# A change to a kernel

A Trainium2 kernel in raw Bass. Each change is traced through the code before it is run; then its result is given, and at the end why.

## The inputs

From the reference program:

~~~python
D_MODEL = 1024
BATCH = 1
SEQ = 512
DEPTH = 1
DEC_BATCH = 8
DEC_SEQ = 1
PAST_LEN = 2048
PAGE_SIZE = 128
H_A = 4
DK_A = 128
DV_A = 128
W_QK_A = H_A * DK_A
W_V_A = H_A * DV_A
C_CONV = 2 * W_QK_A + W_V_A
CONV_W = 4
CHUNK = 64
H_B = 8
HD_B = 64
W_B = H_B * HD_B
MOBA_BLOCK = 256
MOBA_TOPK = 3
Q_BLOCK = 64
ROPE_THETA = 500000.0
ROT_DIM = HD_B // 4
D_FF = 4 * D_MODEL
EPS = 1e-6
SPLIT_SIZES = (C_CONV, W_V_A, H_A, H_A, W_B, W_B, W_B, D_MODEL, D_MODEL)
N_IN = C_CONV + W_V_A + 2 * H_A + 3 * W_B + 2 * D_MODEL
F32 = jnp.float32
kernel_name = 'hybrid_gated_delta_moba_step'
_drawn_inputs = setup_inputs
def setup_inputs(seed: int = 0) -> dict:
    key = jax.random.key(seed)
    keys = jax.random.split(key, 20)
    n_pages = PAST_LEN // PAGE_SIZE
    n_pool = (DEC_BATCH * n_pages * 5) // 4
    def normal(k, shape, scale):
        return jax.random.normal(k, shape, F32) * scale
    def gain(k, shape):
        return 1.0 + normal(k, shape, 0.02)
    perm = jax.random.permutation(keys[4], n_pool)
    page_table = perm[:DEC_BATCH * n_pages].reshape(DEC_BATCH, n_pages).astype(jnp.int32)
    dt = jnp.exp(jax.random.uniform(keys[9], (DEPTH, H_A), F32, math.log(1e-3), math.log(1e-1)))
    return {
        'x_prompt': normal(keys[0], (BATCH, SEQ, D_MODEL), 1.0),
        'x_sample': normal(keys[1], (DEC_BATCH, DEC_SEQ, D_MODEL), 1.0),
        'cache_k': normal(keys[2], (DEPTH, n_pool, PAGE_SIZE, H_B, HD_B), 1.0),
        'cache_v': normal(keys[3], (DEPTH, n_pool, PAGE_SIZE, H_B, HD_B), 1.0),
        'page_table': page_table,
        'state_delta': normal(keys[5], (DEPTH, DEC_BATCH, H_A, DK_A, DV_A), 0.05),
        'state_conv': normal(keys[6], (DEPTH, DEC_BATCH, CONV_W - 1, C_CONV), 1.0),
        'norm1_w': gain(keys[7], (DEPTH, D_MODEL)),
        'w_in': normal(keys[8], (DEPTH, D_MODEL, N_IN), D_MODEL ** -0.5),
        'conv_w': normal(keys[10], (DEPTH, CONV_W, C_CONV), CONV_W ** -0.5),
        'a_log': jnp.log(jax.random.uniform(keys[11], (DEPTH, H_A), F32, 1.0, 16.0)),
        'dt_bias': dt + jnp.log(-jnp.expm1(-dt)),
        'delta_norm_w': gain(keys[12], (DEPTH, DV_A)),
        'w_proj_a': normal(keys[13], (DEPTH, W_V_A, D_MODEL), W_V_A ** -0.5),
        'w_proj_b': normal(keys[14], (DEPTH, W_B, D_MODEL), W_B ** -0.5),
        'w_out': normal(keys[15], (DEPTH, D_MODEL, D_MODEL), D_MODEL ** -0.5),
        'norm2_w': gain(keys[16], (DEPTH, D_MODEL)),
        'w_up': normal(keys[17], (DEPTH, D_MODEL, D_FF), D_MODEL ** -0.5),
        'w_down': normal(keys[18], (DEPTH, D_FF, D_MODEL), D_FF ** -0.5),
        'norm_f_w': gain(keys[19], (D_MODEL,)),
    }
def setup_inputs(seed=0):
    import zlib
    import numpy as np
    out = dict(_drawn_inputs(seed))
    spreads = {}
    factors = {'delta_norm_w': 65.478,
     'norm2_w': 9.353,
     'norm_f_w': 23.397,
     'cache_k': 4.447,
     'cache_v': 4.073}
    for name, (base, spread) in spreads.items():
        noise = np.random.default_rng([zlib.crc32(name.encode()), seed]).standard_normal(out[name].shape)
        drawn = base * np.exp(spread * noise) if base else spread * noise
        out[name] = jnp.asarray(drawn.astype(out[name].dtype))
    for name, factor in factors.items():
        out[name] = (out[name] * factor).astype(out[name].dtype)
    return out
~~~

## The kernel

This version passes the check below. Parts that the changes do not touch are left out, as marked.

~~~python
from contextlib import ExitStack
import numpy as np
import concourse.bass as bass
from concourse import mybir
ALU = mybir.AluOpType
ACT = mybir.ActivationFunctionType
AX = mybir.AxisListType
F32 = mybir.dt.float32
F32R = mybir.dt.float32r
I32 = mybir.dt.int32
U8 = mybir.dt.uint8
P = 128
# ... lines 13 to 15 left out
NT = SEQ + NS
KT = DM // P
# ... lines 18 to 43 left out
U_GATE = N1
U_MERGE = U_GATE + 16
U_OUT = U_MERGE + 8
U_MLP = U_OUT + 8
NU = U_MLP + 64
K_ID, K_ONE, K_TRI, K_PAST, K_LT8, K_ROPE = 0, 128, 256, 384, 896, 960
K_PAGE = K_ROPE + 5 * ROT
K_PICK = K_PAGE + HB
K_N = K_PICK + 4
LEVELS = 7
TILES = (4, 0, 1, 2, 3)
SPLIT_ORDER = (0, 2, 1, 3, 4, 6, 5, 7)
STAGES = (["sums", "decays", "turn", "products", "start"]
          + [f"{part}{lv}" for lv in range(1, LEVELS) for part in ("left", "right")]
          + ["inverse_k", "new_v", "new_state", "normalise", "turn_out", "keep_out"])
LAG = 4
def delta_order():
    slots = [[(stage, c) for c in range(p, NCH, 2) for stage in STAGES] for p in range(2)]
    n = len(slots[0])
    order = []
    for i in range(n + LAG):
        if i < n:
            order.append(slots[0][i])
        if i >= LAG:
            order.append(slots[1][i - LAG])
    return order
GROUPS = NS * NPAGE // 2
ROUNDS = GROUPS // 2
U_C, U_Z, U_TURN = 13, 25, 7
S_ROWS = 98
NC12, NWOVEN = U_Z - U_C, N1 - U_C
def keys_in_unit(u):
    return 2 if 7 <= u < 12 else 0
# ... lines 77 to 89 stand in the diff
                     ("sm_oms", 13), ("sel_turn", 15), ("sel_red", 16), ("sel2_turn", 17), ("select", 18), ("bias", 20),
# ... lines 91 to 97 stand in the diff
        fill[6 + half].append(("sm_rows", half))
# ... lines 99 to 106 stand in the diff
            if r == 15:
                fill[at + 2].append(("turn_values", 0))
    return fill
R_N1, R_N2, R_CW, R_DN, R_NF, R_N = 0, 8, 16, 64, 65, 73
def constants():
    i = np.arange(P)
    c = np.zeros((P, K_N), np.float32)
    c[:, K_ID:K_ID + P] = np.eye(P)
    c[:, K_ONE:K_ONE + P] = 1.0
    c[:, K_TRI:K_TRI + P] = i[:, None] <= i[None, :]
    c[:, K_PAST + SEQ - P:K_PAST + SEQ] = np.where(i[None, :] <= i[:, None], 0.0, -BIG)
    n = np.arange(8)
    c[:, K_LT8:K_LT8 + 64] = (n[None, :] < n[:, None]).reshape(1, 64)
    inv = np.exp(np.arange(HALF, dtype=np.float32) * np.float32(-2.0 * np.log(500000.0) / ROT))
    pos = np.full((5, P), PAST, np.float32)
    pos[:4] = np.arange(SEQ).reshape(4, P)
    ang = pos.T[:, :, None] * inv
    c[:, K_ROPE:K_PAGE] = np.concatenate([np.cos(ang), np.sin(ang)], -1).reshape(P, 5 * ROT)
    c[:, K_PAGE:K_PICK] = (i // 4 % HB)[:, None] == np.arange(HB)[None, :]
    c[:, K_PICK:] = ((i % 4) ^ (i // 32))[:, None] == np.arange(4)[None, :]
    m = np.zeros((P, LEVELS - 1, P), np.float32)
    for lv in range(LEVELS - 1):
        s = 1 << lv
        low = ((i[:, None] // s) % 2 == 1) & (i[None, :] // s == i[:, None] // s - 1)
        m[:, lv] = low.T if lv else low
    return c, m.reshape(P, (LEVELS - 1) * P)
class Link:
    def __init__(self, eng, sem):
        self.eng, self.sem, self.n = eng, sem, 0
# ... lines 136 to 139 left out
def hybrid_step(nc, const_f, const_m, x_prompt, x_sample, cache_k, cache_v, page_table, state_delta, state_conv,
# ... lines 141 to 148 left out
    with ExitStack() as ctx:
        pos = [16512]
        def at(name, shape, dt=F32, offset=None):
            size = int(np.prod(shape[1:])) * (1 if dt == U8 else 4)
            if offset is None:
                offset = pos[0]
                pos[0] += (size + 31) // 32 * 32
            return nc.alloc_sbuf_tensor_at(name, shape, dt, offset=offset)
# ... lines 157 to 166 left out
        gate_a = at("gate_a", [P, 8, NT], F32, ht_at)
# ... lines 168 to 234 left out
        xn = at("xn", [P, 2, NT], F32, r2 + 16640 + 4096)
        r1 = pos[0]
        ring = at("ring", [P, 4, 2, WB], F32, r1)
        lg = at("lg", [P, NS, HB, NPAGE], F32, r1 + 16384)
        mtv = at("mtv", [P, 4, WB], F32, r1 + 20480)
        cmf = at("cmf", [P, LEVELS - 1, P], F32, r1 + 20480)
        sq_ = [at("sqb0", [P, HA, DA], F32, r1 + 20480), at("sqb1", [P, HA, DA], F32, r1 + 26624)]
        st = at("st", [P, 2, HA, DA], F32, r1 + 22528)
        tm = at("tm", [P, NCH, CC], F32, r1 + 28672)
        xin = at("xin", [P, 5, DM], F32, r1 + 28672)
        wr = at("wr", [R_N, P], F32, r1 + 28672 + 20480)
        yn = at("yn", [P, 5, DM], F32, r1 + 28672 + 20480 + 512)
        state = at("state", [P, NS * HA, DA], F32, r2)
        dbc = at("dbc", [P, DA, NS * HA], F32, r2 + 16640)
        zs = at("zs", [P, 4, NT], F32, r1 + 53248)
        mts = at("mts", [NS, 3 * WB], F32, r1 + 53248)
        mq = at("mq", [P, 2, NT], F32, r1 + 77952)
        scr = at("scr", [3 * NS, CC], F32, r1 + 70144)
        rtmp = at("rtmp", [P, 2, SEQ], F32, r1 + 28672)
        otmp = at("otmp", [NS, WB], F32, r1 + 32768)
        qt = at("qt", [P, 4, SEQ], F32, r1 + 61568)
        kt = at("kt", [P, 4, SEQ], F32, r1 + 69760)
        d0 = r1 + 61568
        qgt = at("qgt", [P, 2, HA, P], F32, d0)
        Dm = at("Dm", [P, 2, HA, P], F32, d0 + 4096)
        Em = at("Em", [P, 2, HA, P], F32, d0 + 8192)
        An = at("An", [P, 2, HA, P], F32, d0 + 12288)
        qkt = at("qkt", [P, 2, HA, P], F32, d0 + 16384)
        sts = at("sts", [P, 4, HA, DA], F32, ht_at + 4 * NT * 4)
        sts6 = at("sts6", [P, HA, DA], F32, rb_at)
# ... lines 265 to 270 stand in the diff
        sgb = at("sgb", [P, NT], F32, r1 + 55328)
        mx_ = at("mx_", [P, NT], F32, r1 + 57408)
        sqh = at("sqh", [P, 2, NT], F32, r1 + 33280)
        ssum = at("ssum", [P, NT], F32, r1 + 37440)
        rel = at("rel", [P, 2, NT], F32, r1 + 39520)
        uu = at("uu", [P, 2, NT], F32, r1 + 43680)
        ys = at("ys", [NS, DM], F32, r1 + 61568)
        assert r1 + 82208 <= 229376, r1 + 82208
        ps = ctx.enter_context(nc.psum_tensor("ps", [P, 8 * 512], F32))
        def bank(b, n=512, rows=P):
            return ps[0:rows, b * 512:b * 512 + n]
        def unit_ps(b):
            return ps[:, b * 1024 + 256:b * 1024 + 256 + NT]
        ident, ones = cf[:, K_ID:K_ID + P], cf[:, K_ONE:K_ONE + P]
        def sem(name):
            return ctx.enter_context(nc.semaphore(name))
        def bc(ap, shape):
            return ap.broadcast_to(shape)
        (c_landed, x_landed0, x_landed1, x_landed2, x_landed3, x_landed4, pt_landed, st_landed, stored, stored_kv,
         stored_cs, ht_kept, ht_landed, id_landed, wr_landed, qb_kept, qb_landed, qb_rest) = [sem(n) for n in (
            "c_landed", "x_landed0", "x_landed1", "x_landed2", "x_landed3", "x_landed4", "pt_landed", "st_landed",
            "stored", "stored_kv", "stored_cs", "ht_kept", "ht_landed", "id_landed", "wr_landed", "qb_kept", "qb_landed", "qb_rest")]
        x_landed = [x_landed0, x_landed1, x_landed2, x_landed3, x_landed4]
        w_landed = [sem(f"w_landed{i}") for i in range(4)]
        kv_landed = [sem(f"kv_landed{i}") for i in range(4)]
        a_own, v_own, g_own = sem("a_own"), sem("v_own"), sem("g_own")
        w_split_hi, w_split_lo, unit_done = sem("w_split_hi"), sem("w_split_lo"), sem("unit_done")
        unit_out = sem("unit_out")
        names = """x_squares eps_set x_roots y_ready y_turned ht_turned ht_out xn_ready xh_out xl_out mq_turned mt_out mts_out vn_out rope_k
            k_prod k_red tap_out conv_out th_out silu_out tm_turned tm_out qk_turned qk_out att_sums att_max att_exp pt_turned
# ... lines 301 to 304 left out
            on_ready on_turned on_gated ona_h_out ona_l_out bd_out sd_out gate_out mix_ready
            mh_out ml_out h_out sq2_out ssum_ready hx_h hx_l rel_out relsq_out uu_ready uh_out ul_out yt_turned
            hw_out h_half sq_half sum_half yf_sums yf_root yf_inv ys_done y_act y_dve v_scaled vb_masked vb_turned att_norm att_turned""".split()
        S = {n: sem(n) for n in names}
# ... lines 309 to 318 left out
        once_at = {name: (engine, i) for engine, steps in once.items() for i, name in enumerate(steps)}
# ... lines 320 to 328 left out
        def w_source(u):
# ... lines 330 to 334 left out
            if u < U_MERGE:
                branch, j = divmod(u - U_GATE, 8)
# ... lines 337 to 343 left out
        def load_unit(eng, u):
            if u >= 4:
                eng.wait_ge(S_lo, u - 3)
            for half, src in enumerate(w_source(u)):
# ... lines 348 to 353 left out
                act.wait_ge(unit_done, base + (u - 1))
            act.activation(w_high[:, u % 2], w_raw[:, s], ACT.Copy).then_inc(S_hi, 1)
        def split_low(dve, u, base=0):
            dve.wait_ge(S_hi, base + (u + 1))
            dve.tensor_tensor(w_low[:, u % 2], w_raw[:, u % 4], w_high[:, u % 2].bitcast(F32),
                              ALU.subtract).then_inc(S_lo, 1)
        def product(pe, u, out, rhs_h, rhs_l, ks=range(KT), before_k=None, first=0, whole=None):
            n, last = whole or len(ks), None
            for i, k in enumerate(ks):
                if before_k is not None:
                    before_k(i)
                for w, x in ((w_high, rhs_h), (w_high, rhs_l), (w_low, rhs_h)):
                    for a, b in ((0, 256), (256, NT)):
                        last = pe.matmul(out[:, a:b], w[:, u % 2, k, :], x[:, i, a:b],
                                         start=(first + i == 0 and w is w_high and x is rhs_h),
                                         stop=(first + i == n - 1 and w is w_low), skip_group_check=True)
            return last
        def out_ps(j):
            return unit_ps((U_OUT + j) % 2 + (2 if j < 2 else 0))
        def score_bank(n, cols=512):
            return bank(4 + n % 2, cols)
        turn_bank, rows_bank = bank(6), bank(7)
        def woven_ps(m):
            return unit_ps((U_C + m) % 2)
        def turned_half(k, half):
            first = 2048 * (1 - half) + 256 * k
            return ps[:, first:first + 256]
        def token_half(ap, half):
            return ap[:, 256 * half:256 * half + 256]
# ... lines 383 to 389 stand in the diff
            return b + 1 + b // 4
        block = ctx.enter_context(nc.Block())
        @block.sync
        def _(sp):
            sp.dma_start(cf[:, 0:P], const_f[:, 0:P]).then_inc(id_landed, 16)
            sp.dma_start(xin[0:NS, 4, :], xs).then_inc(x_landed[4], 16)
            for t in range(4):
                sp.dma_start(xin[:, t, :], xp[t * P:(t + 1) * P, :]).then_inc(x_landed[t], 16)
            load_unit(sp, 0)
            load_unit(sp, 1)
            sp.dma_start(cf[:, P:], const_f[:, P:]).then_inc(c_landed, 16)
            sp.dma_start(cmf[:], const_m.rearrange("p (l c) -> p l c", l=LEVELS - 1)).then_inc(c_landed, 16)
            sp.dma_start(alog[:], bc(a_log, [P, HA])).then_inc(c_landed, 16)
            sp.dma_start(dtb[:], bc(dt_bias, [P, HA])).then_inc(c_landed, 16)
            sp.dma_start(scr[:], state_conv[0].rearrange("b i c -> (b i) c")).then_inc(c_landed, 16)
            load_unit(sp, 2)
            load_unit(sp, 3)
            sp.dma_start(pt[:], page_table.rearrange("b n -> (b n)").rearrange("(o n) -> o n", o=1)).then_inc(pt_landed, 16)
            sp.dma_start(sc_sample[0, :, 0:2, :], state_conv[0, :, 1:3, :]).then_inc(stored, 16)
            sp.wait_ge(pt_landed, 16)
            npool = cache_k.shape[1]
            def keep_queries():
                sp.wait_ge(*done("rope_q"))
                sp.dma_start(qb_dram, mts[:, 0:WB]).then_inc(qb_kept, 16)
                sp.wait_ge(qb_kept, 16)
                for first, last, landed in ((0, 1, qb_landed), (1, NS, qb_rest)):
                    sp.dma_start(qb[:, first:last].rearrange("p b c -> p (b c)"),
                                 bc(qb_dram[first:last].rearrange("(o b) c -> o (b c)", o=1), [P, (last - first) * WB]))\
                        .then_inc(landed, 16)
# ... lines 419 to 443 left out
            for n in range(NA):
                if n and n % 2 == 0 and U_C + 5 + n // 2 < U_GATE + 4:
# ... lines 446 to 509 left out
            for i, (t, half) in enumerate(((3, 0), (3, 512), (1, 0), (1, 512))):
# ... lines 511 to 520 left out
        def _(g):
# ... lines 522 to 593 left out
            behind[KEYS_BEFORE] = U_GATE + 2
# ... lines 595 to 656 left out
        def _(act):
# ... lines 658 to 666 left out
            for i, t in enumerate(TILES):
                n = P if t < 4 else NS
                act.wait_ge(x_landed[t], 16)
                A(junk[0:n, :], xin[0:n, t, :], ACT.Square, scale=DM ** -0.5, accum_out=ss[0:n, t:t + 1])\
# ... lines 671 to 677 left out
            for half in range(2):
                act.wait_ge(S["y_turned"], 3 + 2 * half)
                for i, k in enumerate(SPLIT_ORDER):
                    act.wait_ge(S["xl_out"], KT * half + max(i, 1))
                    A(token_half(xh[:, k], half), turned_half(k, half), ACT.Copy,
                      scale=fw[:, R_N1 + k:R_N1 + k + 1]).then_inc(S["xh_out"], 1)
# ... lines 684 to 702 left out
            m_of = {u: (j if kind == "q" else 4 + j if kind == "k" else 8 + j)
                    for u, (kind, j, _) in enumerate(UNITS1) if kind in "qkv"}
            def head_out(n):
                act.wait_ge(S["qk_turned"], n + 1)
                A((qt if n < 4 else kt)[:, n % 4], bank(7), ACT.Copy, scale=ATT_SCALE if n < 4 else 1.0)\
                    .then_inc(S["qk_out"], 1)
            for u, (kind, j, _) in enumerate(UNITS1[:U_C]):
# ... lines 710 to 729 left out
                else:
                    A(baf[:], unit_ps(u % 2)[0:8, :], ACT.Copy).then_inc(unit_out, 1)
# ... lines 732 to 734 left out
                if u == 7:
                    act.wait_ge(*done("ba_out"))
                    A(beta[:], ba[:, :, 0:HA], ACT.Tanh, scale=0.5).then_inc(*did("sig_out"))
                    link(A(alog[:], alog[:], ACT.Exp))
                    act.wait_ge(*done("sp_in"))
                    link(A(gt[:], gt[:], ACT.Exp, scale=-1.0))
# ... lines 741 to 747 left out
            def conv_taps(m):
# ... lines 749 to 751 left out
                A(cvr[:, m % 2], woven_ps(m)[:, 0:SEQ], ACT.Copy, scale=fw[:, R_CW + 36 + m:R_CW + 37 + m])\
                    .then_inc(S["tap_out"], 1)
                A(tail[:, m], woven_ps(m)[:, SEQ - 3:NT], ACT.Copy).then_inc(unit_out, 1)
            def conv_tanh(m):
                act.wait_ge(S["conv_out"], m + 1)
                act.wait_ge(unit_out, U_C + m + 1)
                A(woven_ps(m)[:, 0:SEQ], cvr[:, m % 2], ACT.Tanh).then_inc(S["th_out"], 1)
            def z_tanh(m):
                act.wait_ge(unit_done, U_C + m + 1)
                A(zs[:, m - NC12], woven_ps(m), ACT.Tanh, scale=0.5).then_inc(unit_out, 1)
# ... lines 762 to 767 left out
            def exp_scores(n):
# ... lines 769 to 774 left out
                A(prob[:, n % 2, 0:N], score_bank(n, N), ACT.Exp, scale=-1.0, bias=nbias[:, n % 3:n % 3 + 1],
# ... lines 776 to 785 left out
            for n in range(NA):
# ... lines 787 to 810 left out
                if n == 26:
                    act.wait_ge(S["bd_out"], 1)
                    A(xp4[:, :, :, 0], cvs[:], ACT.Tanh).then_inc(*did("sm_tanh"))
# ... lines 814 to 821 left out
                        act.wait_ge(S["tm_out"], 8)
                    A(sqc[:].rearrange("p a d -> p (a d)"), tm[:, c, 0:2 * HA * DA], ACT.Square).then_inc(S["sq_out"], 1)
                if n == 3:
                    act.wait_ge(S["mt_out"], 12)
                    act.wait_ge(S["mts_out"], 12)
                    act.dma_start(v_prompt[0, 0].rearrange("(t p) h d -> p t (h d)", p=P), mtv[:])\
                        .then_inc(stored_kv, 16)
                    act.dma_start(v_sample[0].rearrange("b s h d -> (b s) (h d)"), mts[:, 2 * WB:])\
                        .then_inc(stored_kv, 16)
                if h == TURN_AT and q_t >= 1:
                    attention_high(q_t - 1)
            act.wait_ge(*done("sm_sums"))
            A(bank(4, 64), bank(4, 64), ACT.Sqrt, bias=eps[:])
            act.wait_ge(S["sq_red"], NCH)
            A(qks[:], qks[:], ACT.Sqrt, bias=eps[:]).then_inc(*did("ssr_out"))
            A(ss[:, 0:1], eps[:], ACT.Tanh)
            act.wait_ge(S["k_scaled"], 1)
            for i, scaled in ((0, "q_scaled"), (1, "k_scaled")):
                for h in range(HA):
                    part = tm[:, 1, i * 512 + h * DA:i * 512 + (h + 1) * DA]
                    last = A(part, part, ACT.Copy, scale=qks[:, 1, HA * i + h:HA * i + h + 1])
                last.then_inc(S[scaled], 1)
            act.wait_ge(S["pt_turned"], NA)
            act.wait_ge(S["att_pv"], NA)
            act.wait_ge(S["tm_turned"], NC12)
            def gate(n):
                u = U_GATE + n
                if n < 12:
                    load_unit(act, u + 4)
# ... lines 851 to 857 stand in the diff
            def by_head(ap):
                return ap.rearrange("p (h c) -> p h c", h=HA)
            def decays(c):
                p, X = c % 2, by_head(slot_banks(c % 2)[0])
                act.wait_ge(S["gb_sums"], c + 1)
                if c >= 2:
                    act.wait_ge(S["ona_l_out"], c - 1)
                A(glx[:, c, 0:HA], X[:, :, P - 1], ACT.Exp).then_inc(S["dec_in"], 1)
                for h in range(HA):
                    last = A(An[:, p, h], X[:, h], ACT.Abs, scale=-1.0, bias=gc[:, c, h:h + 1])
                last.then_inc(S["dec_in"], 1)
                act.wait_ge(S["dec_in"], 2 * c + 2)
                A(An[:, p], An[:, p], ACT.Exp, scale=-1.0).then_inc(S["dec_n"], 1)
                act.wait_ge(S["dec_n"], c + 1)
                A(glx[:, c, HA:], An[:, p, :, P - 1], ACT.Copy).then_inc(S["gl_out"], 1)
                if c < 2:
                    act.wait_ge(S["q_scaled"], c + 1)
                    for h in range(HA):
                        last = A(sq_[p][:, h], tm[:, c, h * DA:(h + 1) * DA], ACT.Copy, scale=egc[:, c, h:h + 1])
                    last.then_inc(S["qg_scaled"], 1)
            filled = delta_fill()
            for i, (stage, c) in enumerate(delta_order()):
                p, rep = c % 2, c // 2
                lv = int(stage[-1]) if stage[-1].isdigit() else 0
                n_lv = (LEVELS - 1) * rep + lv
                X, Y = (by_head(b) for b in slot_banks(p))
                if stage == "decays":
                    if c != 2:
                        decays(c)
# ... lines 887 to 925 left out
                elif stage == "keep_out":
# ... lines 927 to 930 left out
                    if c == 0:
                        A(ss[:, 0:1], eps[:], ACT.Tanh)
                for what, k in filled[i]:
                    if what == "gate" and k % 4 == 3:
                        gate(k // 4)
                    elif what == "sm_rows":
                        act.wait_ge(*done(f"sm_kv{k}"))
                        act.wait_ge(S["k_prod"], 40)
                        A(srow[:, k], bank(6 + k, 512, S_ROWS), ACT.Copy).then_inc(*did(f"sm_rows{k}"))
                    elif what == "sm_osq":
                        act.wait_ge(*done("sm_dlt"))
                        A(sn[:], so[:], ACT.Square).then_inc(*did("sm_osq"))
                    elif what == "sm_oroot":
                        act.wait_ge(*done("sm_oms"))
                        A(sn[:], sn[:], ACT.Sqrt).then_inc(*did("sm_oroot"))
                    elif what == "sm_oh":
                        act.wait_ge(*done("sm_on"))
                        A(ona_h[:, :, SEQ:NT], sn[:].rearrange("p (h b) -> p h b", h=HA), ACT.Copy).then_inc(*did("sm_oh"))
                    elif what == "lg_exp":
                        act.wait_ge(*done("lg_biased"))
                        A(lg[:], lg[:], ACT.Exp, scale=ATT_SCALE).then_inc(*did("lg_exp"))
                        A(own[:], own[:], ACT.Exp, scale=ATT_SCALE).then_inc(*did("own_exp"))
                    elif what == "tail_out":
                        act.wait_ge(*done(f"tail_turned{k}"))
                        act.wait_ge(S["k_prod"], 24)
                        A(cst[:, 512 * k:512 * k + 512], bank(6, 512, 3 + NS), ACT.Copy).then_inc(*did(f"tail_out{k}"))
                        if k == 2:
                            act.wait_ge(*done("tail_out2"))
                            act.dma_start(sc_prompt[0, 0], cst[0:3, :]).then_inc(stored_cs, 16)
                            act.dma_start(sc_sample[0, :, 2, :], cst[3:3 + NS, :]).then_inc(stored_cs, 16)
# ... lines 961 to 967 stand in the diff
            gate(15)
            for j in range(8):
                split_high(act, U_MERGE + j + 2)
                act.wait_ge(S["mix_ready"], j + 1)
                A(mh[:, j], mx_[:], ACT.Copy, scale=0.5).then_inc(S["mh_out"], 1)
            for j in range(8):
                split_high(act, U_OUT + j + 2)
                act.wait_ge(S["h_out"], j + 1)
                if j >= 2:
                    act.wait_ge(S["ssum_ready"], j - 1)
                A(sqh[:, j % 2], ht[:, j], ACT.Square).then_inc(S["sq2_out"], 1)
                A(xh[:, j], ht[:, j], ACT.Copy, scale=fw[:, R_N2 + j:R_N2 + j + 1]).then_inc(S["hx_h"], 1)
            def mlp(g, last=False):
                for i in range(16):
                    if 1 <= i <= 8:
                        act.wait_ge(S["uu_ready"], g * 8 + i)
                        A(mh[:, i - 1], uu[:, (i - 1) % 2], ACT.Copy).then_inc(S["uh_out"], 1)
                    if not (last and i >= 14):
                        split_high(act, U_MLP + i + 2, g * 16)
                    if i < 8:
                        act.wait_ge(unit_done, g * 16 + (U_MLP + i + 1))
                        A(rel[:, i % 2], unit_ps((U_MLP + i) % 2), ACT.Relu).then_inc(S["rel_out"], 1)
                        act.wait_ge(S["rel_out"], g * 8 + (i + 1))
                        A(rel[:, i % 2], rel[:, i % 2], ACT.Square).then_inc(S["relsq_out"], 1)
                    if last and i >= 8:
                        j = i - 8
                        if j >= 2:
                            act.wait_ge(S["ssum_ready"], 8 + j - 1)
                        if j == 7:
# ... lines 997 to 1003 left out
                        A(hw[:, j], ht[:, j], ACT.Copy, scale=fw[:, R_NF + j:R_NF + j + 1]).then_inc(S["hw_out"], 1)
# ... lines 1005 to 1011 left out
            A(rstd[:, 0:4], ps[:, 1024:1028], ACT.Sqrt, bias=eps[:], scale=1.0 / DM).then_inc(S["yf_root"], 1)
            A(rstd[0:NS, 4:5], ps[0:NS, 1028:1029], ACT.Sqrt, bias=eps[0:NS], scale=1.0 / DM).then_inc(S["yf_root"], 1)
            act.wait_ge(S["yf_inv"], 1)
            for i, (t, turned, first) in enumerate(((0, 2, 0), (2, 4, 1024))):
                act.wait_ge(S["yt_turned"], turned)
                A(yy[:, t], ps[:, first:first + DM], ACT.Copy, scale=rstd[:, t:t + 1]).then_inc(S["y_act"], 1)
# ... lines 1018 to 1020 left out
        def _(v):
            link = Link(v, v_own)
            TT, TS, STT = v.tensor_tensor, v.tensor_scalar, v.scalar_tensor_tensor
            link(v.memset(ba[:], 0.0))
            v.memset(eps[:], EPS).then_inc(S["eps_set"], 1)
            for i, t in enumerate(TILES):
# ... lines 1027 to 1044 left out
            split_low(v, 0)
            for half in range(2):
                for i, k in enumerate(SPLIT_ORDER):
                    v.wait_ge(S["xh_out"], KT * half + i + 2)
                    STT(token_half(xl[:, k], half), turned_half(k, half), fw[:, R_N1 + k:R_N1 + k + 1],
                        token_half(xh[:, k], half).bitcast(F32), ALU.mult, ALU.subtract).then_inc(S["xl_out"], 1)
            split_low(v, 1)
# ... lines 1052 to 1089 left out
            def conv(m):
# ... lines 1091 to 1094 left out
                for back in (1, 2, 3):
                    ins = STT(c[:, back:SEQ], x[:, 0:SEQ - back], w[3 - back], c[:, back:SEQ], ALU.mult, ALU.add)
# ... lines 1097 to 1100 left out
            def conv_silu(m):
                v.wait_ge(S["th_out"], m + 1)
                v.wait_ge(S["conv_out"], m + 1)
                STT(cvr[:, m % 2], woven_ps(m)[:, 0:SEQ], 1.0, cvr[:, m % 2], ALU.add, ALU.mult)\
                    .then_inc(S["silu_out"], 1)
            def z_silu(m):
                v.wait_ge(unit_out, U_C + m + 1)
                STT(zs[:, m - NC12], zs[:, m - NC12], 1.0, woven_ps(m), ALU.add, ALU.mult)\
                    .then_inc(*did(f"z_out{m - NC12}"))
            n_red = 0
            for u, (kind, j, _) in enumerate(UNITS1[:U_C]):
                if u != 4:
                    split_low(v, u + 2)
                if u == 4:
                    v.wait_ge(S["mts_out"], 4)
                    sample_rotate().then_inc(*did("rope_q"))
                    split_low(v, u + 2)
# ... lines 1118 to 1168 left out
            for n in range(NA):
# ... lines 1170 to 1175 left out
                if n % 2 == 0 and n:
# ... lines 1177 to 1180 left out
                    split_low(v, U_C + m + 2)
# ... lines 1182 to 1207 left out
            split_low(v, U_GATE + 1)
# ... lines 1209 to 1241 left out
            def new_gated():
# ... lines 1243 to 1245 left out
                STT(sn[:].rearrange("p (h b) -> p h b", h=HA), so[:].rearrange("p (b h) -> p h b", h=HA),
# ... lines 1247 to 1312 left out
            def keep_values(b):
# ... lines 1314 to 1319 left out
                else:
                    v.wait_ge(S["vb_masked"], masked(b - 1))
                    STT(vb[:], bank(6), pick, vb[:], ALU.mult, ALU.add).then_inc(S["vb_masked"], 1)
# ... lines 1323 to 1331 left out
            for i, (stage, c) in enumerate(delta_order()):
# ... lines 1333 to 1340 left out
                elif stage == "products":
# ... lines 1342 to 1344 left out
                    for h in range(HA):
                        ins = STT(An[:, p, h], Y[:, h], nbeta[:, c, h:h + 1], An[:, p, h],
# ... lines 1347 to 1364 left out
                elif stage == "new_state":
# ... lines 1366 to 1368 left out
                    else:
# ... lines 1370 to 1372 left out
                        for h in range(HA):
                            ins = STT(st[:, (c + 1) % 2, h], st[:, c % 2, h], glx[:, c, h:h + 1],
# ... lines 1375 to 1383 left out
                elif stage == "keep_out":
                    v.wait_ge(S["on_turned"], c + 1)
                    for h in range(HA):
                        ins = STT(An[:, p, h], Y[:, h], fw[:, R_DN:R_DN + 1],
# ... lines 1388 to 1391 left out
                       ALU.subtract).then_inc(S["ona_l_out"], 1)
                for what, n in filled[i]:
                    if what == "key":
                        reduce_keys(KEYS_BEFORE + n, 1)
                    elif what == "low":
                        split_low(v, U_GATE + n)
                    elif what == "sm_prep":
                        new_rows()
                    elif what == "sm_bc":
                        new_factors()
                    elif what == "sm_delta":
                        new_outputs()
                    elif what == "sm_oms":
                        new_means()
                    elif what == "sm_on":
                        new_gated()
                    elif what == "sm_onl":
                        new_low()
                    elif what == "sel_red":
                        reduce_pages()
                    elif what == "select":
                        select_blocks()
                    elif what == "lg_bias":
                        bias_scores()
                    elif what == "row_sums":
                        sum_rows()
                    elif what == "den_out":
                        denominators()
                    elif what == "mask":
# ... lines 1421 to 1430 stand in the diff
            link(v.tensor_copy(o_s[:].rearrange("p c (q b) -> p q c b", q=2), bank(7, 4 * NS).rearrange("p (q c b) -> p q c b", q=2, c=4)))
            v.wait_ge(S["vn_out"], 4)
            for hh in range(2):
                sl = slice(64 * hh, 64 * hh + 64)
                w_own = s3[sl, :].rearrange("p (b c e) -> p c b e", b=NS, e=2)[:, :, :, hh]
                w_den = s4[sl, :].rearrange("p (b c e) -> p c b e", b=NS, e=2)[:, :, :, hh]
                o4 = s5[sl, :].rearrange("p (c b) -> p c b", c=4)
                link(TT(o4, w_own, vnew_s[sl], ALU.mult))
                link(TT(o4, o4, o_s[sl], ALU.add))
                link(TT(s6[sl, :].rearrange("p (c b) -> p c b", c=4), o4, w_den, ALU.mult))
            v.wait_ge(v_own, link.n)
            v.tensor_copy(s4[:, 0:32], s6[:]).then_inc(*did("os_ready"))
            v.wait_ge(*done("os_h"))
            TT(onb_l[:, :, SEQ:NT], s4[:, 0:32].rearrange("p (c b) -> p c b", c=4), onb_h[:, :, SEQ:NT].bitcast(F32),
               ALU.subtract).then_inc(*did("os_l"))
            split_low(v, U_MERGE + 1)
            v.wait_ge(stored, 32)
            for j in range(8):
                u = U_MERGE + j
                v.wait_ge(unit_done, u + 1)
# ... lines 1451 to 1457 stand in the diff
                if j < 7:
                    split_low(v, u + 2)
                v.wait_ge(S["mix_ready"], j + 1)
                v.wait_ge(S["mh_out"], j + 1)
                STT(ml[:, j], mx_[:], 0.5, mh[:, j].bitcast(F32), ALU.mult, ALU.subtract).then_inc(S["ml_out"], 1)
                v.wait_ge(S["ml_out"], j + 1)
            split_low(v, U_OUT + 1)
            for j in range(8):
                v.wait_ge(unit_done, U_OUT + j + 1)
                v.wait_ge(ht_landed, 16 * (j + 1))
                TT(ht[:, j], out_ps(j), ht[:, j], ALU.add).then_inc(S["h_out"], 1)
                split_low(v, U_OUT + j + 2)
                v.wait_ge(S["sq2_out"], j + 1)
                if j == 0:
                    v.tensor_copy(ssum[:], sqh[:, 0]).then_inc(S["ssum_ready"], 1)
                else:
                    v.wait_ge(S["ssum_ready"], j)
                    TT(ssum[:], ssum[:], sqh[:, j % 2], ALU.add).then_inc(S["ssum_ready"], 1)
                v.wait_ge(S["hx_h"], j + 1)
                STT(xl[:, j], ht[:, j], fw[:, R_N2 + j:R_N2 + j + 1], xh[:, j].bitcast(F32), ALU.mult, ALU.subtract)\
                    .then_inc(S["hx_l"], 1)
            v.wait_ge(*done("ss_sums"))
            link(TS(rb[:], unit_ps(2), 1.0 / DM, EPS, ALU.mult, ALU.add))
            v.reciprocal(rb[:], rb[:]).then_inc(*did("inv_ready"))
            v.wait_ge(*done("inv_ready"))
            def mlp(g, last=False):
                for i in range(16):
                    if 1 <= i <= 8:
                        v.wait_ge(S["uh_out"], g * 8 + i)
                        TT(ml[:, i - 1], uu[:, (i - 1) % 2], mh[:, i - 1].bitcast(F32), ALU.subtract)\
                            .then_inc(S["ul_out"], 1)
                    if i >= 8:
                        j = i - 8
                        v.wait_ge(unit_done, g * 16 + (U_MLP + i + 1))
                        if last and j == 7:
                            TT(ht[:, 7, 0:256], unit_ps((U_MLP + i) % 2)[:, 0:256], ht[:, 7, 0:256], ALU.add)\
                                .then_inc(S["h_half"], 1)
                            TT(ht[:, 7, 256:NT], unit_ps((U_MLP + i) % 2)[:, 256:NT], ht[:, 7, 256:NT], ALU.add)\
                                .then_inc(S["h_out"], 1)
                        else:
                            TT(ht[:, j], unit_ps((U_MLP + i) % 2), ht[:, j], ALU.add).then_inc(S["h_out"], 1)
                    if not (last and i >= 14):
                        split_low(v, U_MLP + i + 2, g * 16)
# ... lines 1501 to 1535 left out
        def _(pe):
            mm, tr = pe.matmul, pe.transpose
            def turn4(dst_bank, srcs, n=P):
                for i, s in enumerate(srcs):
# ... lines 1540 to 1542 left out
            for i, t in enumerate(TILES):
# ... lines 1544 to 1565 left out
            def first_unit():
                pe.wait_ge(S["xl_out"], 1 + KT)
                for half, (a, b) in enumerate(((0, 256), (256, NT))):
                    for i, k in enumerate(SPLIT_ORDER):
# ... lines 1570 to 1611 left out
            for u, (kind, j, _) in enumerate(UNITS1[:U_C]):
# ... lines 1613 to 1626 left out
                else:
                    product(pe, u, unit_ps(u % 2), xh, xl, before_k=between).then_inc(unit_done, 1)
# ... lines 1629 to 1653 left out
            def gate(n, first=0, last=KT):
                u = U_GATE + n
                if first == 0:
                    pe.wait_ge(S_lo, u + 1)
                    if n < 2:
                        pe.wait_ge(*done(f"z_out{2 + n}"))
                    else:
                        pe.wait_ge(S["gate_out"], n if n < GATES_DELTA else n - 1)
                end = product(pe, u, gate_ps(n), xh[:, first:last], xl[:, first:last], range(first, last),
                              whole=KT, first=first)
                if last == KT:
                    end.then_inc(unit_done, 1)
# ... lines 1666 to 1732 left out
            gate(0, 0, 2)
            pv_prompt(NA - 1)
            gate(0, 2, 8)
            gate(1, 0, 2)
# ... lines 1737 to 1806 left out
            def value_round(n):
                b, part = divmod(n, 4)
                if n == 0:
                    pe.wait_ge(*done("lg_exp"))
                elif part == 0:
                    pe.wait_ge(S["vb_masked"], masked(b - 1))
                for g in (2 * n, 2 * n + 1):
                    pe.wait_ge(kv_landed[g % 4], 32 * (2 * NS + g // 4 + 1))
                    for i in range(2):
                        strip = 2 * (g % 2) + i
                        last = mm(bank(6)[32 * strip:32 * strip + 32, :],
                                  lg[:, b].rearrange("p h (s r) -> p r (h s)", r=4)[:, part],
                                  ring[:, g % 4, i, :], start=(part == 0), stop=(part == 3), skip_group_check=True)
                    last.then_inc(S["pv_done"], 1)
            def heads(out, pairs):
                for h in range(HA):
                    for i, (left, right) in enumerate(pairs):
# ... lines 1824 to 1835 left out
            def turn_heads(out, srcs):
                for h, src in enumerate(srcs):
# ... lines 1838 to 1840 left out
            for i, (stage, c) in enumerate(delta_order()):
# ... lines 1842 to 1847 left out
                if stage == "sums":
                    if c >= 2:
                        pe.wait_ge(S["s_out"], c - 1)
                    elif c == 0:
                        pe.wait_ge(S["gate_out"], 1)
# ... lines 1853 to 1918 left out
                    from_state = [(lambda h: qgt[:, p, h], lambda h: st[:, c % 2, h])] if c else []
                    heads(Y, from_state + [(lambda h: qkt[:, p, h], lambda h: An[:, p, h])])\
                        .then_inc(S["o_sums"], 1)
                elif stage == "turn_out":
                    pe.wait_ge(S["on_ready"], c + 1)
                    turn_heads(Y, [sq_[p][:, h] for h in range(HA)]).then_inc(S["on_turned"], 1)
                for what, k in filled[i]:
                    if what == "gate":
                        gate(k // 4, 2 * (k % 4), 2 * (k % 4) + 2)
                    elif what == "sm_bcast":
                        spread_factors()
                    elif what == "sm_kv":
                        state_products(k)
                    elif what == "sm_turn":
                        turn_state_rows()
                    elif what == "sm_osum":
                        sum_outputs()
                    elif what == "sel_turn":
                        turn_scores()
                    elif what == "sel2_turn":
                        turn_pages()
                    elif what == "bias":
                        spread_bias()
                    elif what == "den":
                        sum_weights()
                    elif what == "tail":
                        turn_tail(k)
                    elif what == "round":
                        value_round(k)
# ... lines 1948 to 1964 stand in the diff
            gate(15, 4, 8)
            pe.wait_ge(*done("os_l"))
            for j in range(8):
                u, b = U_MERGE + j, 2 * (1 - j % 2)
                pe.wait_ge(S_lo, u + 1)
                if j == 1:
                    pe.wait_ge(S["gate_out"], 16)
                elif j >= 2:
                    pe.wait_ge(S["mix_ready"], j - 1)
                product(pe, u, unit_ps(b), ona_h, ona_l, range(4))
                product(pe, u, unit_ps(b + 1), onb_h, onb_l, range(4, 8)).then_inc(unit_done, 1)
            for j in range(8):
                u = U_OUT + j
                pe.wait_ge(S_lo, u + 1)
                if j >= 4:
                    pe.wait_ge(S["h_out"], j - 1)
                else:
                    pe.wait_ge(S["mix_ready"], 7 if j < 2 else 8)
                product(pe, u, out_ps(j), mh, ml,
                        before_k=(lambda k: pe.wait_ge(S["ml_out"], k + 1)) if j == 0 else None).then_inc(unit_done, 1)
            def mlp(g):
                for i in range(16):
                    u = U_MLP + i
                    pe.wait_ge(S_lo, g * 16 + (u + 1))
                    if i < 2 or i >= 10:
                        pe.wait_ge(S["h_out"], g * 8 + (7 + i if i < 2 else 8 + i - 9))
                    else:
                        pe.wait_ge(S["rel_out"], g * 8 + (i - 1))
                    wait_u = (lambda k: pe.wait_ge(S["ul_out"], g * 8 + (k + 1))) if i == 8 else None
# ... lines 1994 to 1996 left out
                    product(pe, u, unit_ps(u % 2), rh, rl, before_k=wait_u).then_inc(unit_done, 1)
                    if i == 0 and isinstance(g, int):
                        pe.wait_ge(S["ssum_ready"], 8)
                        for a, b in ((0, 256), (256, NT)):
                            last = mm(unit_ps(2)[:, a:b], ones, ssum[:, a:b], start=True, stop=True)
# ... lines 2002 to 2037 left out
def kernel(**inputs):
# ... lines 2039 to 2048 left out
    for i, shape in enumerate(_OUTS):
# ... lines 2050 to 2053 left out
~~~

## The check

Each version is built for the chip and then run in the instruction-level simulator with its race detector on. The run must end, and the outputs must be finite and agree with the reference within bounds. A version can fail by a data race, a semaphore race, a deadlock, NaN or inf, wrong values, a read of memory that it has not written, or a refusal by the build. The simulator fills memory that was never written with NaN and refuses most reads of bytes that still belong to an earlier tile.

## Change 1, to the kernel above

~~~diff
--- before.py
+++ after.py
@@ -77,13 +77,13 @@
 def keys_in_step(n):
     return 2 if n % 8 == 5 or n >= 24 and n % 2 else 1
 KEYS_BEFORE = sum(keys_in_unit(u) for u in range(U_C)) + sum(keys_in_step(n) for n in range(NA))
-ROUNDS_DELTA = 26
-GATES_DELTA = 9
+ROUND_ITEMS = (24, 27, 29, 31, 33, 38, 40, 42, 45, 48, 50, 54, 56, 58, 62, 66, 69, 72, 75, 78, 80, 81, 84, 87)
+GATES_DELTA = 10
 def delta_fill():
     fill = [[] for _ in range(len(delta_order()))]
     for i in range(GROUPS - KEYS_BEFORE):
         fill[i - (i >= 9)].append(("key", i))
-    quarters = [0, 1, 1, 2, 2, 3, 3, 6, 8, 9, 10, 11, 13, 14, 16, 17, 18, 19, 20, 21, 36, 42, 43, 45, 46, 47, 48, 82, 83, 88, 89]
+    quarters = [0, 1, 1, 2, 2, 3, 3, 6, 8, 9, 10, 11, 13, 14, 16, 17, 18, 19, 20, 21, 28, 30, 32, 39, 41, 47, 50, 55, 58, 62, 68, 72, 75, 81, 84]
     for i, at in enumerate(quarters):
         fill[at].append(("gate", 5 + i))
     for name, at in (("sm_prep", 2), ("sm_bcast", 4), ("sm_bc", 4), ("sm_turn", 8), ("sm_delta", 9), ("sm_osq", 10), ("sm_osum", 12),
@@ -91,7 +91,7 @@
                      ("lg_bias", 21), ("lg_exp", 21), ("row_sums", 22), ("den", 25), ("den_out", 26), ("sm_oroot", 36), ("sm_on", 39),
                      ("sm_oh", 40), ("sm_onl", 41)):
         fill[at].append((name, 0))
-    for u, at in ((3, 3), (4, 6), (5, 14), (6, 19), (7, 30), (8, 47), (9, 60)):
+    for u, at in ((3, 3), (4, 6), (5, 14), (6, 19), (7, 29), (8, 43), (9, 57), (10, 74)):
         fill[at].insert(0, ("low", u))
     for half in range(2):
         fill[5 + half].append(("sm_kv", half))
@@ -99,8 +99,7 @@
     for k in range(3):
         fill[11 + k].append(("tail", k))
         fill[12 + k].append(("tail_out", k))
-    for r in range(ROUNDS_DELTA):
-        at = 24 + 13 * r // 5 + (r == 24)
+    for r, at in enumerate(ROUND_ITEMS):
         fill[at].append(("round", r))
         if r % 4 == 3:
             fill[at + 1].append(("mask", r // 4))
@@ -265,6 +264,7 @@
         sts7 = at("sts7", [P, HA, DA], F32, ht_at + 3 * NT * 4)
         sqc = at("sqc", [P, 2 * HA, DA], F32, d0 + 16384)
         gate_b = at("gate_b", [P, 8, NT], F32, d0)
+        gate_89 = at("gate_89", [P, 2, NT], F32, r1 + 33280)
         mh = at("mh", [P, KT, NT], F32R, r1)
         ml = at("ml", [P, KT, NT], F32R, r1 + 16640)
         sga = at("sga", [P, NT], F32, r1 + 53248)
@@ -383,7 +383,9 @@
         def mix_ps(u):
             return unit_ps(u % 2 if u else 3)
         def gate_ps(n):
-            return unit_ps(0 if 0 < n < GATES_DELTA else 1 if n == 0 else n % 2)
+            return unit_ps(0 if 0 < n < GATES_DELTA else 1 if n == 0 else (n + 1) % 2)
+        def kept_gate(n):
+            return gate_a[:, n] if n < 8 else gate_89[:, n - 8] if n < 10 else gate_b[:, n - 8]
         def slot_banks(p):
             return bank(2 + 2 * p), bank(3 + 2 * p)
         def masked(b):
@@ -851,7 +853,7 @@
                 act.wait_ge(unit_done, u + 1)
                 if n == 3:
                     act.wait_ge(*done("sm_kv1"))
-                A((gate_a if n < 8 else gate_b)[:, n % 8], gate_ps(n), ACT.Tanh, scale=0.5).then_inc(S["gate_out"], 1)
+                A(kept_gate(n), gate_ps(n), ACT.Tanh, scale=0.5).then_inc(S["gate_out"], 1)
                 split_high(act, u + 2)
             gate(0)
             attention_high(3)
@@ -961,7 +963,7 @@
             act.wait_ge(S["s_out"], NCH)
             act.dma_start(sd_prompt[0, 0].rearrange("h d e -> d h e"), st[:, NCH % 2]).then_inc(stored, 16)
             act.wait_ge(S["ona_l_out"], NCH)
-            for n in range(9, 15):
+            for n in range(10, 15):
                 gate(n)
             act.wait_ge(*done("os_ready"))
             A(onb_h[:, :, SEQ:NT], s4[:, 0:32].rearrange("p (c b) -> p c b", c=4), ACT.Copy).then_inc(*did("os_h"))
@@ -1421,10 +1423,10 @@
                         keep_values(n)
                 if i == 0:
                     split_low(v, U_GATE + 2)
-            split_low(v, U_GATE + 10)
             split_low(v, U_GATE + 11)
+            split_low(v, U_GATE + 12)
             keep_values(6)
-            for u in range(U_GATE + 12, U_GATE + 17):
+            for u in range(U_GATE + 13, U_GATE + 17):
                 split_low(v, u)
             keep_values(7)
             v.wait_ge(S["vb_turned"], 2)
@@ -1451,7 +1453,7 @@
                 v.wait_ge(S["gate_out"], 16)
                 b = 2 * (1 - j % 2)
                 link(STT(sga[:], gate_a[:, j], 1.0, unit_ps(b), ALU.add, ALU.mult))
-                link(STT(sgb[:], gate_b[:, j], 1.0, unit_ps(b + 1), ALU.add, ALU.mult))
+                link(STT(sgb[:], kept_gate(8 + j), 1.0, unit_ps(b + 1), ALU.add, ALU.mult))
                 if j >= 1:
                     v.wait_ge(S["mh_out"], j)
                 TT(mx_[:], sga[:], sgb[:], ALU.add).then_inc(S["mix_ready"], 1)
@@ -1948,17 +1950,23 @@
                     elif what == "turn_values":
                         turn_values(k)
             pe.wait_ge(S["on_gated"], NCH - 1)
-            gate(9)
+            value_round(24)
+            gate(10, 0, 6)
+            value_round(25)
+            gate(10, 6, 8)
+            gate(11, 0, 4)
             value_round(26)
-            gate(10)
+            gate(11, 4, 8)
+            gate(12, 0, 2)
             value_round(27)
-            gate(11)
+            gate(12, 2, 8)
             value_round(28)
-            gate(12)
+            gate(13, 0, 4)
             value_round(29)
-            gate(13)
+            gate(13, 4, 8)
+            gate(14, 0, 2)
             value_round(30)
-            gate(14)
+            gate(14, 2, 8)
             value_round(31)
             gate(15, 0, 4)
             turn_values(1)
~~~

### Trace

1. Hunks in order.
 - (a) `ROUND_ITEMS` replaces the formula for placing value rounds, and 24 rounds now sit inside the delta loop instead of 26. `GATES_DELTA` goes from 9 to 10.
 - (b) `quarters` has new late entries and four more items. They place gate pieces on PE and gate tanh on ACT.
 - (c) The `low` items move, and one for unit 10 is added.
 - (d) New buffer `gate_89`, [P,2,NT] f32 at r1+33280.
 - (e) `gate_ps` parity flips for n >= 10. `kept_gate` maps gate n to gate_a, gate_89 or gate_b.
 - (f) ACT's tanh writes `kept_gate(n)`, and its tail loop starts at 10.
 - (g) V's tail of `split_low` shifts by one around `keep_values(6)`.
 - (h) The merge reads `kept_gate(8 + j)`.
 - (i) The PE tail interleaves rounds 24 to 31 with pieces of gates 10 to 15.

2. Counts and delta geometry. STAGES has 5+12+6 = 23 entries. Each slot has 46 items and LAG is 4, so the order has 92 items. Chunk 0 ends at item 40, chunk 1 at 49, chunk 2 at 86 and chunk 3 at 91. `quarters` has 35 entries, so k runs from 5 to 39 and gate 9 (k = 36..39) ends at i=34. `ROUND_ITEMS` has 24 entries, rounds 0 to 23. The PE tail issues 24 to 31, 32 in all. No round is missed or doubled.

3. Items at which ACT runs each gate (k%4 == 3): gate 1 at 1, gate 2 at 3, gate 3 at 10, gate 4 at 16, gate 5 at 20, gate 6 at 32, gate 7 at 50, gate 8 at 68, gate 9 at 84. PE's first quarters: gate 6 at 21, gate 7 at 39, gate 8 at 55, gate 9 at 72. PE pieces for gate 10 in the tail are 0-6 and 6-8, for 11 0-4 and 4-8, for 12 0-2 and 2-8, for 13 0-4 and 4-8, for 14 0-2 and 2-8; gate 15 keeps 0-4 and 4-8. Each covers k = 0..7 once. `start` is set only where `first + i == 0` and `stop` only at index 7, because `whole=KT`.

4. Does `split_low` keep pace? `split_low(n)` needs S_hi from ACT's gate n-2, and PE's gate n needs S_lo from it.
 - Low 7 at 29: gate 5 at 20, PE first use at 39.
 - Low 8 at 43: gate 6 at 32, PE at 55.
 - Low 9 at 57: gate 7 at 50, PE at 72.
 - Low 10 at 74: gate 8 at 68, PE after the loop.
 ACT's `load_unit(act, u + 4)` waits for S_lo at u+1, so gate 9 at 84 needs low 9 at 57 and tail gate 10 needs low 10 at 74. No cycle appears in the loop.

5. Can the tail deadlock? V order: low 11, low 12, keep 6, lows 13 to 16, keep 7. PE order: round 24, gate 10 start, round 25, gate 10 end, gate 11 start, round 26, gate 11 end, gate 12 start, round 27.
 Low 11 needs ACT gate 9 at item 84. Low 12 needs ACT gate 10, hence PE gate 10, which waits only for low 10 and gate_out 9. PE's gate 12 start needs low 12, which V issues before keep 6, so it is available before round 27.
 Round 28 waits `vb_masked` at masked(6) = 8, from keep 6, which needs round 27; that is already issued. Gate 13 needs low 13, after keep 6 and ACT gate 11. Low 16 needs ACT gate 14, whose PE part ends before round 31. Keep 7 then follows. ACT's wait for `os_ready` comes after gate 14, and PE's gate 15 needs gate_out 14. Everything drains.

6. Rounds against masks. Round 4 at 33 needs mask 0, placed at 32. Rounds 8, 12, 16 and 20 at 45, 56, 69 and 80 need masks at 43, 55, 67 and 79. Round 24 in the tail waits masked(5) = 7, from mask 5 at item 88, which needs round 23 at 87. `turn_values(0)` stands at 68, after mask 3 at 67. Bank 6 is restarted by `start=(part == 0)` only after that wait. The ring refill lines are left out. `kv_landed` values depend on the group number alone, and the group sequence is unchanged.

7. PSUM of the gates. Unit b covers banks 2b and 2b+1. Gates 1 to 9 use unit 0, and gate 9 waits gate_out 9, which includes gate 8's read. Gate 10 uses unit 1, banks 2 and 3, the banks of delta slot 0. Is chunk 2's last read there finished? `pe.wait_ge(S["on_gated"], NCH - 1)` asks for 3; V gates in the order 0, 1, 2, 3, so chunk 2's read of bank 3 is included.
 Gate 11 is on unit 0 and waits gate_out 10, which includes gate 9. Gate 12, unit 1, waits 11, so gate 10 has been read. Gates 13, 14 and 15 wait 12, 13 and 14, each covering gate n-2. From gate 9 on, consecutive gates use different banks, so there ACT's read never shares a bank with PE's next product. That matters because the Trainium skill's PSUM page says a same-bank, same-quadrant access by two engines is an error. Had the old parity been kept, gate 10 would have met gate 9 on unit 0; the flip avoids that. Merge j=1 uses units 0 and 1 behind `pe.wait_ge(S["gate_out"], 16)`.

8. What does `gate_89` overwrite? NT is 520, so it takes 2*520*4 = 4160 bytes, r1+33280 to r1+37440. `ml` starts at r1+16640 and ends exactly at r1+33280, and `ssum` starts at r1+37440. `tm` at r1+28672 uses 6144 bytes per chunk, so the new buffer covers chunk 0 columns from 1152 (values) and chunk 1 columns 0 to 655 (queries and some keys). Chunks 2 and 3 start at r1+40960, clear of it.

9. Are those chunk 0 and 1 reads over? The first write is gate 8 at item 68 on ACT. ACT has passed chunk 1's `keep_out` at item 49, whose input follows V's gating, which waits `on_turned` for chunk 1, which follows PE's output sums and the `new_v` work before them. Chunk 0 finished at 40. Some reader lines are left out; the printed order puts every chunk 0 and 1 stage at least 18 items earlier, with that chain across engines. `otmp`, `rtmp`, `xin` and `yn` share the range but belong to earlier phases.

10. Later users of the bytes. The merge reads gate_89[0] at j=0 and gate_89[1] at j=1, after V's `gate_out` 16 wait. From j=2 `kept_gate(10)` is gate_b[:, 2], the index written by gate 10. `sqh`, also at r1+33280, is first written by ACT after `h_out` 1, which V raises after the whole merge. Gates 10 to 15 still write gate_b after ACT's `ona_l_out` wait for all chunks, so the delta scratch at d0 is free.

11. Earlier writes into gate_a: gate 6 moves from item 43 to 32 and covers part of `sts`. The wait `done("sm_kv1")` at n == 3 on the same engine precedes it, as it does gate 4 at 16 and gate 5 at 20. Gate 7 moves from 48 to 50. Other readers of `sts` after that are not printed.

12. Weighing. Schedules, parities, semaphore counts and buffer indices agree. The riskiest new access is ACT's write of gate_89[0] at item 68 over `tm` chunks 0 and 1; it is closed by the delta order together with chunk 1's `on_turned`/`keep_out` chain at item 49. The forecast is a pass, with some doubt left for unseen readers of `tm` and `sts`.

Verdict before the run: it passes the check (chance of passing: 86 in 100).

### Result

The version passed the check. It also gave the right result on a Trainium2 chip.

## Why change 1 passed

A near version read memory that it had not written, or went out of bounds:

~~~text
RuntimeError: Attempt to read data for sbuf tensor qgt_144 (id: 101) accessed memory that's potentially conflicting with
  - gate_b_153 (line 155, 
~~~

From that version to this one:

~~~diff
--- before.py
+++ after.py
@@ -265,5 +265,5 @@
         sqc = at("sqc", [P, 2 * HA, DA], F32, d0 + 16384)
         gate_b = at("gate_b", [P, 8, NT], F32, d0)
-        gate_9 = at("gate_9", [P, NT], F32, r1 + 33280)
+        gate_89 = at("gate_89", [P, 2, NT], F32, r1 + 33280)
         mh = at("mh", [P, KT, NT], F32R, r1)
         ml = at("ml", [P, KT, NT], F32R, r1 + 16640)
@@ -386,5 +386,5 @@
             return unit_ps(0 if 0 < n < GATES_DELTA else 1 if n == 0 else (n + 1) % 2)
         def kept_gate(n):
-            return gate_a[:, n] if n < 8 else gate_9[:] if n == 9 else gate_b[:, n - 8]
+            return gate_a[:, n] if n < 8 else gate_89[:, n - 8] if n < 10 else gate_b[:, n - 8]
         def slot_banks(p):
             return bank(2 + 2 * p), bank(3 + 2 * p)
~~~

The easiest place to break is where gate 8's tanh lands. `quarters` now closes gate 8 at item 68, while chunk 2 occupies slot 0 from item 42 to 86. `gate_b` and `qgt` both start at `d0`. One gate row is 520*4 = 2080 bytes, so row 0 of `gate_b` covers all 2048 bytes of `qgt` slot 0 and the first 32 of slot 1.

PE reads `qgt[:, p, h]` for the sums counted by `o_sums`, late in the chunk. In the near version `kept_gate(8)` falls through to `gate_b[:, 0]`. Its message names a read of `qgt` that conflicts with `gate_b`; the instruction pair is likely gate 8's tanh and chunk 2's product.

This version sends gates 8 and 9 to `gate_89` through `gate_89[:, n - 8] if n < 10`. Its bytes, r1+33280 to r1+37440, touch `tm` in chunks 0 and 1 only, which finish by items 40 and 49. The merge reads them back through `kept_gate(8 + j)`.

In the passing kernel gate 8 did write `gate_b`, but at item 89, after chunk 2's last item 86; its 32 bytes in slot 1 were likely free too. The deciding rule, one live owner per byte, comes from the code's offsets and the message.

The trace in hindsight. The forecast was right. Steps 8 and 9 decided it: they checked `gate_89` against `tm` and the delta order. The trace never asked why gate 8 had to leave `gate_b`; step 10 clears `d0` for gates 10 to 15 only, so the `qgt` overlap was not named.

Step 9 is false in "`otmp`, `rtmp`, `xin` and `yn` share the range": `rtmp` ends at r1+32768 and `yn` starts at r1+49664, both outside r1+33280 to r1+37440; only `otmp` and `xin` overlap it.

Steps 6, 9 and 11 rested partly on left-out lines. The pass settles the doubts about unseen readers of `tm` and `sts` for the simulator; the chip run gave the right result too.

To carry over. When a result is produced earlier inside a pipelined loop, compare its destination's byte range with the scratch still live at the new item, and check that its later reader follows the move to the new buffer.
